# A change to a kernel

A Trainium2 kernel in raw Bass. Each change is traced through the code before it is run; then its result is given, and at the end why.

## The inputs

From the reference program:

~~~python
D_MODEL = 2048
BATCH = 1
SEQ = 256
DEPTH = 1
CTX_LEN = 256
GRID_W = 64
N_MIXERS = 3
MIXER_NA = 0
MIXER_GMLP = 1
MIXER_CONV = 2
NA_HEADS = 16
HEAD_DIM = D_MODEL // NA_HEADS
WIN_H = 8
WIN_W = 16
QROWS = 2
GM_WIDTH = 2 * D_MODEL
GM_GROUPS = 16
GM_GROUP_DIM = GM_WIDTH // GM_GROUPS
GM_CHUNK = 128
FFN_DIM = 5504
N_MOD = 6
EPS = 1e-6
H_A = 8
DQK_A = 128
DV_A = 256
D_A = H_A * DV_A
QK_A = H_A * DQK_A
CHUNK = 64
CONV_K = 4
H_B = 16
D_NOPE = 128
D_ROPE = 64
D_HQK = D_NOPE + D_ROPE
D_VB = 128
D_B = H_B * D_VB
Q_LORA = 512
KV_LORA = 512
Q_BLOCK = 128
ROPE_THETA = 10000.0
NEG_INF = -1e30
SPLIT_SIZES = (QK_A, QK_A, D_A, D_A, H_A, H_A, D_A, Q_LORA, KV_LORA, D_ROPE, D_B, D_MODEL, D_MODEL)
N_IN = sum(SPLIT_SIZES)
_drawn_inputs = setup_inputs
def setup_inputs(seed=0):
    out = dict(first_inputs(seed))
    for name, value in second_inputs(seed + 1).items():
        if name != "x":
            out[name + "_2"] = value
    return out
def setup_inputs(seed=0):
    import zlib
    import numpy as np
    out = dict(_drawn_inputs(seed))
    spreads = {}
    factors = {'norm_mix_g': 8.0,
     'b_ada': 2.739,
     'na_q_g': 8.0,
     'na_k_g': 8.0,
     'na_rpb': 8.0,
     'ffn_conv_b': 8.0,
     'norm_g_2': 8.0,
     'mlstm_norm_g_2': 8.0,
     'q_lat_g_2': 8.0,
     'kv_lat_g_2': 8.0,
     'q_norm_g_2': 8.0,
     'k_norm_g_2': 8.0}
    for name, (base, spread) in spreads.items():
        noise = np.random.default_rng([zlib.crc32(name.encode()), seed]).standard_normal(out[name].shape)
        drawn = base * np.exp(spread * noise) if base else spread * noise
        out[name] = __import__('jax').numpy.asarray(drawn.astype(out[name].dtype))
    for name, factor in factors.items():
        out[name] = (out[name] * factor).astype(out[name].dtype)
    return out
~~~

## The kernel

This version passes the check below. Parts that the changes do not touch are left out, as marked.

~~~python
import numpy as np
import concourse.bass as bass
import concourse.mybir as mybir
F32 = mybir.dt.float32
F32R = mybir.dt.float32r
I32 = mybir.dt.int32
ALU = mybir.AluOpType
ACT = mybir.ActivationFunctionType
AX = mybir.AxisListType.X
T = 256
D = 2048
KC = 16
# ... lines 13 to 15 left out
ADA_W = 1024
NRAW = 5
FIRST = (156, 160, 164, 168, 186, 195, 199, 203)
NCH = 8
AHEAD = ((0, 0, 4, 0, 4, 0, 0, 0), (0, 0, 0, 0, 8, 0, 0, 0)) + 5 * ((0, 0, 8, 0, 0, 0, 0, 0),) + (8 * (0,),)
NSPL = 3
# ... lines 22 to 42 left out
        self.engine, self.seen = engine, {}
    def wait_ge(self, sem, val):
        if val > self.seen.get(id(sem), 0):
            self.seen[id(sem)] = val
            self.engine.wait_ge(sem, val)
class Chain:
    def __init__(self, sem):
        self.sem, self.n = sem, 0
    def up(self):
        self.n += 1
        return 1
def mat_tiles(w, segs, k0=0, nk=KC):
    width = sum(s[1] for s in segs)
    step = max(1, 1024 // width)
# ... lines 57 to 71 left out
    def add(name, g, w, segs, k0=0, nk=KC):
# ... lines 73 to 115 left out
        self.opens, self.closes, self.first, self.last = opens, closes, first, last
# ... lines 117 to 119 left out
        self.of = {(name, g): p for p, (name, g, *_) in enumerate(self.prods)}
# ... lines 121 to 123 left out
        up0 = sum(len(p[4]) for p in self.prods[self.of["up", 0]:self.of["down0", 0]])
# ... lines 125 to 129 left out
        late = [t for n in (3, 4, 2) for half in range(2) for t in ada_tiles(n * D + half * ADA_W)]
        plan += qkv[:20] + weave(qkv[20:], late)
        plan += rest[:n_wo]
        last = [t for c in range(5 * D, 6 * D, ADA_W) for t in ada_tiles(c)]
        up = rest[n_wo:n_wo + up0]
# ... lines 135 to 140 left out
        for at in (self.mat_at, self.ada_at, self.chunk_at):
# ... lines 142 to 145 left out
        self.landed, count, before = [], [0] * slots, [None] * slots
# ... lines 147 to 153 left out
        self.steps, self.at, m, self.tile0 = [], {}, 0, []
# ... lines 155 to 182 left out
        self.side = [[] for _ in self.steps]
        self.order, self.use = {}, {}
# ... lines 185 to 194 left out
    def put(self, where, plus, job, key, phase, uses=0):
        self.side[self.at[where] + plus].append((job, key, phase, uses))
# ... lines 197 to 207 left out
def schedule():
    P = Program()
# ... lines 210 to 212 left out
    for phase in range(3):
        P.put(("norm", 9, 0), 0, "rx", 0, phase)
    def mods(at, ch):
        for phase in range(2):
            for z in "xc":
                P.put(at, 0, "mod", (z, ch), phase)
    at = ("chunk", 7, 0)
    P.put(at, 0, "rows", 0, 0)
    for phase in (3, 4):
        P.put(at, 0, "rx", 0, phase)
    P.put(at, 0, "split_hi", 0, 0)
    for phase in (1, 2):
# ... lines 225 to 234 left out
        last = c == NCH - 1
# ... lines 236 to 253 left out
    at = ("early", NCH - 1, 7)
# ... lines 255 to 259 left out
        nxt, late = (("k", g, 0) if g > 1 else ("q", g + 1, 0)), 7 if g == 2 else 0
# ... lines 261 to 265 left out
        at, plus, to, at_mul = places.get(g, (("v", g, 0), (3, 3, 5, 8, 8), ("v", g, 0), (12, 13) if g == 2 else (11, 13)))
        for phase, n in enumerate(plus):
# ... lines 268 to 271 left out
        after = ("q", g + 1, 0) if g < 7 else ("wo", 0, 0)
        if g > 1:
            P.put(after, 0, "v_out", g, 0)
        plus = ((3, 4, 5, 6, 8, 9, 17, 18, 20, 21), (23, 24, 25, 26, 27, 28, 35, 36, 38, 39))
# ... lines 276 to 285 left out
    for s, step in enumerate(P.steps):
# ... lines 287 to 297 left out
    def turned(name, g, at, plus):
        P.put(at, plus, "turned", (name, g), 0, 1)
        P.put(at, plus + 1, "turned", (name, g), 1)
    def residual(name, nxt, plus, norm):
        for g in range(4):
            at, n = ((name, g + 1, 0), plus) if g < 3 else (nxt, 0 if norm else plus)
# ... lines 304 to 330 stand in the diff
    residual("down1", ("tail2", 0, 0), 0, "h")
    for i in range(8):
        if i < 6:
            turned("xh", i, ("down1", i // 2 + 1, 0), 6 + 3 * (i % 2))
        else:
# ... lines 336 to 342 stand in the diff
    for phase, n in ((0, 0), (1, 4), (2, 5), (5, 7), (6, 9), (3, 12), (4, 13)):
        P.put(("mqk", 0, 0), n, "small", 0, phase, phase in (1, 3))
    for z, nxt in enumerate((("lat", 1, 0), ("small", 0, 0))):
        for phase in range(2):
# ... lines 347 to 355 left out
        after = ("mqk", g + 1, 0) if g < 3 else ("sig", 0, 0)
# ... lines 357 to 362 left out
    after = {x: seq[i + 1] for i, x in enumerate(seq[:-1])}
# ... lines 364 to 366 left out
        nxt = (*after[x], 0)
# ... lines 368 to 394 left out
    for g in range(4):
        nxt = ("wb", g + 1, 0) if g < 3 else ("wout", 0, 0)
        P.put(nxt, 0, "wb_out", g, 0)
        for i in range(2):
            turned("y", 2 * g + i, nxt, 4 + 2 * i)
        P.put(("wout", g + 1, 0) if g < 3 else ("end", 0, 0), 0, "out", g, 0)
    P.count()
# ... lines 402 to 408 stand in the diff
        "lat1_hi", "m_centre", "m_qk", "m_a", "m_e", "m_den", "m_sq", "m_r", "qr_sq", "q_rope",
        "qn_sq", "kn_sq", "q_tok", "k_tok", "l_max", "l_exp", "l_sum", "gated", "ha_hi", "ob_hi",
        "rrow", "m_conv", "mv_ones", "grow", "zeros", "y_part", "y", "y_hi", "xo")
def build(nc, I, out):
    P = schedule()
    plan, steps = P.plan, P.steps
    base = 16512
    def at(name, shape, dt, kb):
        return nc.alloc_sbuf_tensor_at(name, shape, dt, offset=base + int(kb * KB))
    S = {n: nc.alloc_semaphore("s_" + n) for n in SEMS}
# ... lines 419 to 421 left out
    wh = [at(f"wh{i}", [128, 1024], F32R, 20 + 4 * i) for i in range(NSPL)]
    wl = [at(f"wl{i}", [128, 1024], F32R, 32 + 4 * i) for i in range(NSPL)]
    X = at("X", [128, KC, T], F32, 44)
    XT = at("XT", [128, 2, D], F32, 44)
    ada_acc = [at(f"ada_acc{i}", [128, ADA_W], F32, 60 + 4 * i) for i in range(2)]
    AHL = {w: at(f"AHL_{w}", [128, 2, ADA_W], F32R, kb) for w, kb in (("wo", 116), ("down0", 166))}
# ... lines 428 to 430 left out
    used = [68]
    def const(name, shape, dt=F32):
# ... lines 433 to 437 left out
    ident = const("ident", [128, 128])
    ones = const("ones", [128, 128])
    means = const("means", [128, 7])
    sel = const("sel", [128, 2])
# ... lines 442 to 447 left out
    MOD = const("MOD", [128, 6, KC])
# ... lines 449 to 454 left out
    g2 = const("g2", [128, KC])
# ... lines 456 to 468 left out
    RQ = const("RQ", [128, 2, 8])
# ... lines 470 to 472 left out
    xsq = const("xsq", [128, 2, 4])
    xss = const("xss", [128, 2])
    xr = const("xr", [128, 2])
# ... lines 476 to 478 left out
    A1 = const("A1", [128, 2, KC])
# ... lines 480 to 484 left out
    XC = at("XC", [128, KC, T], F32, 140)
# ... lines 486 to 501 left out
    EV = [at(f"EV{i}", [128, 2, T], F32, kb) for i, kb in enumerate((178, 66, 172, 192))]
    padt = at("padt", [120, 2, 128], F32, 192)
    rpbt = at("rpbt", [120, 2, 31], F32, 194)
# ... lines 505 to 513 stand in the diff
    CA = [at(f"CA{i}", [128, 2, T], F32, 154 + 2 * i) for i in range(2)]
    UP = [at(f"UP{i}", [128, 2, T], F32, 158 + 2 * i) for i in range(2)]
    CE = [at(f"CE{i}", [128, T], F32, 162 + i) for i in range(2)]
    HHL = at("HHL", [128, 2, KC, T], F32R, 76)
# ... lines 518 to 549 left out
    RROW = at("RROW", [128, T], F32, 178)
# ... lines 551 to 553 left out
    GA = at("GA", [128, 2, D], F32, 108)
    GB = at("GB", [128, 2, D], F32, 124)
    PG = [nc.alloc_psum_tensor(f"PG{i}", [128, 2, 512], F32) for i in range(2)]
    PS = [nc.alloc_psum_tensor(f"PS{i}", [128, 512], F32) for i in range(NB)]
# ... lines 558 to 565 stand in the diff
        return P.use[job, key, phase] + more
    def emptying(u):
        return S[f"side{u % NB}"]
    def free(u):
        return emptying(u), u // NB + (u % NB < 3)
    def full(u):
        return S["side"], u + 1
    def emptied(u):
        return emptying(u), u // NB + 1 + (u % NB < 3)
    def nth(job, key, phase):
        return P.order[job, key, phase] + 1
    def turn(name, g):
        return g if name == "k" and g < 2 else P.of[name, g] + 1
    def out_sem(name, g):
        return S[f"out{turn(name, g) % 2}"]
# ... lines 581 to 584 left out
    def result(name, g):
        return PG[turn(name, g) % 2]
    def q_result(g):
        return result("q", g)[:, 0, :]
# ... lines 589 to 594 stand in the diff
    def q_squares(g):
        return ESQ[g] if g < 2 else SQ[0]
# ... lines 597 to 611 left out
        return a.rearrange("p (a n) -> p a n", a=2)
    def cols4(a, g):
# ... lines 614 to 630 stand in the diff
        return RX[:, T:2 * T] if z == "c" else RX[:, 0:T]
# ... lines 632 to 643 left out
        for z, dst, src in (("x", X, I["xT"]), ("c", XC, I["ctxT"])):
# ... lines 645 to 670 left out
    def gpsimd(po):
# ... lines 672 to 674 left out
        for dst, src in consts:
# ... lines 676 to 684 left out
        for h in range(16):
# ... lines 686 to 688 left out
            for half in range(2):
                src = bass.AP(pad_dram, (h * 15 + 5 - half) * 128, [[1, 64], [128, 6], [1, 64]])
# ... lines 691 to 696 left out
        w.wait_ge(*product_done("wo", 0))
        po.dma_start(XT[:, :, :], I["x"].rearrange("(j p) d -> p j d", p=128)).then_inc(S["xtload"], 16)
        w.wait_ge(*product_done("wo", 3))
        po.dma_start(GATE["down0"][:, :], I["b_gate"][1:2, :].to_broadcast([128, D])).then_inc(S["gbias"], 16)
# ... lines 701 to 706 stand in the diff
            po.tensor_tensor(CE[b][:, :], CE[b][:, :], CA[b][:, 1, :], ALU.mult).then_inc(S["glu"], 1)
        w.wait_ge(*product_done("small", 0))
        for b in range(2):
            po.memset(MV[b][:, :, :, T:T + 1], 1.0).then_inc(S["mv_ones"], 1)
# ... lines 711 to 729 left out
    def tensor(pe):
# ... lines 731 to 776 left out
        def operands(name, k):
# ... lines 778 to 783 left out
            if name == "wo":
# ... lines 785 to 791 stand in the diff
                return HID[:, 0, k, :], HID[:, 1, k, :]
            if name in ("qr", "qn", "v", "kn", "v2"):
                z = name in ("v2", "kn")
                w.wait_ge(*emptied(use("turned", (f"lat{int(z)}", k // 2), 0)))
# ... lines 796 to 799 left out
            if name == "wb":
                w.wait_ge(*emptied(use("turned", ("ob", k // 2), 0)))
                return WHL[:, 0, k, :], WHL[:, 1, k, :]
            if name == "wout":
                w.wait_ge(*emptied(use("turned", ("y", k // 2), 0)))
# ... lines 805 to 824 stand in the diff
                for j, to in enumerate(dst):
                    end = pe.matmul(to[:, 0:T], lo[:, 128 * j:128 * j + 128], xh, start=False, stop=step.last,
                                    skip_group_check=True)
# ... lines 828 to 846 left out
        def piece(job, key, phase):
# ... lines 848 to 904 left out
            elif (job, phase) == ("k_sum", 0):
                w.wait_ge(S["k_sq"], 2 * key + 2)
                w.wait_ge(*free(u))
                for n in range(4):
                    end = pe.matmul(ps[32 * n:32 * n + 32, 0:T], ones[:, 0:32],
                                    k_squares(key, n // 2)[:, T * (n % 2):T * (n % 2) + T], start=True, stop=True,
                                    skip_group_check=True)
                end.then_inc(S["side"], 1)
            elif (job, phase) == ("k_mul", 0):
# ... lines 914 to 917 left out
                for t in range(2):
                    for n in range(2):
                        end = pe.matmul(ps[:, T * t:T * t + T], SEL[:, 2 * j + t, :], KRL[:, n, :], start=t == 0 and n == 0,
                                        stop=n == 1, skip_group_check=True)
                end.then_inc(S["side"], 1)
# ... lines 923 to 936 stand in the diff
                if phase == 0:
                    w.wait_ge(*out_done("q", g))
                    w.wait_ge(S["k_lo"], h + 1)
                    for t in range(2):
                        w.wait_ge(*free(u + t))
                        to, cols = bank(u + t)[:, :], slice(128 * t, 128 * t + 128)
# ... lines 943 to 953 left out
                elif phase == 8:
                    w.wait_ge(*out_done("v", g))
                    for t in range(2):
                        w.wait_ge(*emptied(use("attn", h, 6, t)))
                    w.wait_ge(*free(u))
                    for kc in range(4):
                        end = pe.matmul(ps[:, 0:256], VB[b][:, kc, 128 * hh:128 * hh + 128], PT[:, kc, :], start=kc == 0,
# ... lines 961 to 967 stand in the diff
                                    start=n == 0, stop=n == 1, skip_group_check=True)
                end.then_inc(S["side"], 1)
# ... lines 970 to 1007 left out
            elif (job, phase) == ("turned", 0):
                name, i = key
                src = turns[name][0]
                if name in ("lat0", "lat1"):
                    w.wait_ge(S["lat_r"], int(name[3]) + 1)
                elif name == "ha":
                    w.wait_ge(S["gated"], P.order["gate", ("silu", i // 2), 1] + 1)
                elif name == "ob":
                    w.wait_ge(S["gated"], P.order["gate", ("out", i // 2), 1] + 1)
# ... lines 1017 to 1036 stand in the diff
                w.wait_ge(S["k_tok" if k_side else "q_tok"], key + 1)
                rope = KRH if k_side else QRR
                for i in range(2):
                    w.wait_ge(*free(u + i))
                    for hh in range(2):
                        for n in range(2):
                            c0 = T * hh + 128 * n
# ... lines 1044 to 1046 left out
                for i in range(2):
                    for n in range(2):
                        c0 = T * i + 128 * n
# ... lines 1050 to 1082 left out
        for s, step in enumerate(steps):
# ... lines 1084 to 1091 left out
    def scalar(ac):
# ... lines 1093 to 1105 left out
        def piece(job, key, phase):
# ... lines 1107 to 1127 left out
            elif (job, phase) == ("ada_red", 2):
# ... lines 1129 to 1134 left out
                ac.activation(AHL["wo" if key < 6 else "down0"][:, 0, :], ada_acc[key % 2][:, :],
                              ACT.Copy).then_inc(S["ada_hi"], 1)
            elif job == "square":
                z, g = key
# ... lines 1139 to 1152 stand in the diff
                w.wait_ge(S["mod_t"], n + 1)
                ac.activation(mod_to(z, ch)[0], MT[n % 6][:, :], ACT.Identity, bias=shift(z, ch)).then_inc(S["mod_hi"], 1)
            elif (job, phase) == ("q_out", 0):
# ... lines 1156 to 1159 left out
                ps = q_result(g).rearrange("p (a n) -> p a n", n=64)
# ... lines 1161 to 1204 left out
            elif job == "attn":
                h, g = key, key // 2
                hh, b = h % 2, g % 2
                for t in range(2):
# ... lines 1209 to 1217 left out
                    elif phase == 7:
# ... lines 1219 to 1222 left out
                        ac.activation(rev(PT, 128 * t, [[1024, 128], [256, 4], [64, 2]]),
                                      bank(u)[:, :].rearrange("p (a c n) -> p a c n", a=4, c=2),
                                      ACT.Copy).then_inc(emptying(u), 1)
                if phase == 9:
                    u = use("attn", h, 8)
                    w.wait_ge(*full(u))
# ... lines 1229 to 1236 stand in the diff
                g, b = key, key % 2
                if g == 0:
                    w.wait_ge(S["convw"], 32)
# ... lines 1240 to 1245 stand in the diff
                                        scale=fcw[:, ch, 1:2])
                end.then_inc(S["centre"], 1)
            elif (job, phase) == ("up_out", 5):
# ... lines 1249 to 1253 left out
            elif (job, phase) == ("up_out", 6):
                g, b = key, key % 2
                if g >= 22:
                    w.wait_ge(*product_done("down0", 3))
                w.wait_ge(S["glu"], g + 1)
                ac.activation(HID[:, 0, g % 22, :], CE[b][:, :], ACT.Copy).then_inc(S["h_hi"], 1)
            elif (job, phase) == ("rope", 0) and key < 2:
# ... lines 1261 to 1269 stand in the diff
                for n in range(2):
                    ac.activation(KR1[:, n, :], bank(u)[:, 64 * n:64 * n + 64], ACT.Square, accum_out=krs[:, n:n + 1])
                ac.activation(KRR[:, :, :], bank(u)[:, 0:128].rearrange("p (a n) -> p a n", a=2),
                              ACT.Copy).then_inc(emptying(u), 1)
# ... lines 1274 to 1291 left out
                end.then_inc(out_sem("lat", key), 1)
# ... lines 1293 to 1412 left out
            elif job == "mla":
# ... lines 1414 to 1431 left out
                elif phase == 8:
# ... lines 1433 to 1435 left out
                    for n in range(2):
                        c0 = 2 * (h % 2) + 1 - n
                        end = ac.activation(OB[:, n, 128 * h:128 * h + 128], bank(u)[:, 128 * n:128 * n + 128], ACT.Copy,
                                            scale=lsum[:, c0:c0 + 1])
                    end.then_inc(emptying(u), 1)
            elif (job, phase) == ("turned", 1):
                (name, i), u = key, use("turned", key, 0)
                dst, gain = turns[name][1], turns[name][3]
                if name == "ha":
                    w.wait_ge(*emptied(use("mla", 15, 7)))
                elif name == "ob":
                    w.wait_ge(*product_done("mixb", 3))
                elif name == "xh":
                    w.wait_ge(*product_done("up", 42))
# ... lines 1450 to 1470 stand in the diff
                    for ch in range(2):
                        end = ac.activation(dst[:, 0, 2 * i + ch, :], bank(u)[:, T * ch:T * ch + T], ACT.Copy,
                                            scale=gain[:, 2 * i + ch:2 * i + ch + 1])
                end.then_inc(S[name + "_hi"], 1)
# ... lines 1475 to 1479 left out
        for s, step in enumerate(steps):
# ... lines 1481 to 1484 left out
    def vector(dv):
# ... lines 1486 to 1514 left out
                    dv.tensor_tensor(wl[n % NSPL][:, 0:x], src, wh[n % NSPL][:, 0:x], ALU.subtract).then_inc(S["lo"], 1)
                front[0] += 1
        def rsqrt(src, n, eps, sem=None, mean=1, to=None):
# ... lines 1518 to 1561 left out
        def piece(job, key, phase):
# ... lines 1563 to 1626 left out
            elif job == "norm":
# ... lines 1628 to 1632 left out
                rsqrt(xss[:, :], 2, 0.0, to=(xr[:, :], S["xr"], n))
            elif job == "presum":
                w.wait_ge(S["xsq"], 4 * P.order["norm", key, 0] + 3)
# ... lines 1636 to 1646 stand in the diff
                if n >= 6:
                    w.wait_ge(S["mod_lo"], n - 5)
                w.wait_ge(S["rx"], 1)
                w.wait_ge(S["gain"], ch // 2 + 1)
                src = (XC if z == "c" else X)[:, ch, :]
# ... lines 1652 to 1654 left out
            elif (job, phase) == ("mod", 1):
                z, ch = key
# ... lines 1657 to 1706 left out
                dv.tensor_tensor(KRL[:, 1, :], KY[:, :], KRL[:, 0, :], ALU.subtract).then_inc(S["k_rl"], 1)
# ... lines 1708 to 1717 left out
                dv.tensor_tensor(KL[g % 2][:, j, :], KBf[g % 2][:, j, :], KH[:, j, :], ALU.subtract).then_inc(S["k_lo"], 1)
# ... lines 1719 to 1751 left out
            elif job == "res":
# ... lines 1753 to 1760 left out
                dv.tensor_tensor(RTMP[:, 0, :], result(name, g)[:, 0, :], gate, ALU.mult).then_inc(c.sem, c.up())
                dv.tensor_tensor(RTMP[:, 1, :], result(name, g)[:, 1, :], gate, ALU.mult).then_inc(out_sem(name, g), 1)
                for j in range(2):
                    w.wait_ge(*((c.sem, c.n) if j == 0 else out_done(name, g)))
# ... lines 1765 to 1771 stand in the diff
                g, b, z = key, key % 2, phase - 3
                ch, u, dst = g + 43 * z, UP[b][:, z, :], CA[b][:, z, :]
# ... lines 1774 to 1786 left out
            elif (job, phase) == ("rope", 0):
# ... lines 1788 to 1819 left out
                src = ang_
                for part in TURN:
# ... lines 1822 to 1824 left out
                    src = t_
# ... lines 1826 to 1828 left out
                dv.tensor_scalar(t_, t_, -3.1415925, None, ALU.max).then_inc(S["rope"], 1)
# ... lines 1830 to 1836 stand in the diff
                w.wait_ge(c.sem, c.n)
                dv.tensor_scalar(gates[:, 0, :], gates[:, 0, :], gb[:, 0:1], None, ALU.add)
                dv.tensor_scalar(gates[:, 1, :], gates[:, 1, :], gb[:, 1:2], None,
                                 ALU.add).then_inc(out_sem("small", 0), 1)
# ... lines 1841 to 1877 left out
            elif (job, phase) == ("lat", 1):
                w.wait_ge(S["lat_sq"], key + 1)
                y = rsqrt(lss[:, 2 * key:2 * key + 2], 2, EPS, mean=512)
                dv.tensor_tensor(LTMP[:, :, :], LTMP[:, :, :], y.unsqueeze(2).to_broadcast([128, 2, 512]),
                                 ALU.mult).then_inc(S["lat_r"], 1)
# ... lines 1883 to 1889 stand in the diff
                dv.tensor_tensor(MU[b][:, :, :], result("mqk", g)[:, :, :].rearrange("p a (c n) -> p (a c) n", c=2),
                                 RROW[:, :].unsqueeze(1).to_broadcast([128, 4, T]), ALU.mult).then_inc(out_sem("mqk", g), 1)
            elif job == "m_conv" and 1 <= phase <= 2:
                g, b = key, key % 2
                pair = (2 * phase - 2, 2 * phase - 1)
                for k in (2, 1, 0):
                    d, before = 3 - k, c.n
                    for n, j in enumerate(pair):
                        ch = 8 * (j // 2) + 2 * g + j % 2
# ... lines 1899 to 1990 left out
            elif job == "mla":
# ... lines 1992 to 2009 left out
                elif phase == 4:
                    w.wait_ge(S["l_exp"], h + 1)
                    if h >= 2:
                        w.wait_ge(*emptied(use("mla", h - 2, 7)))
                    c0 = 2 * (h % 2)
                    dv.reciprocal(lsum[:, c0:c0 + 2], s1[:, 10:12]).then_inc(S["l_sum"], 1)
# ... lines 2016 to 2039 stand in the diff
                        end = dv.scalar_tensor_tensor(out=dst[:, 1, k, :], in0=src, scalar=gain[:, k:k + 1],
                                                      in1=dst[:, 0, k, :], op0=ALU.mult, op1=ALU.subtract)
                if gain is None:
# ... lines 2043 to 2081 left out
            dv.tensor_scalar(g, g, n ** -0.5, None, ALU.mult).then_inc(S["scales"], 1)
        for s, step in enumerate(steps):
# ... lines 2084 to 2148 left out
~~~

## The check

Each version is built for the chip and then run in the instruction-level simulator with its race detector on. The run must end, and the outputs must be finite and agree with the reference within bounds. A version can fail by a data race, a semaphore race, a deadlock, NaN or inf, wrong values, a read of memory that it has not written, or a refusal by the build. The simulator fills memory that was never written with NaN and refuses most reads of bytes that still belong to an earlier tile.

## Change 1, to the kernel above

~~~diff
--- before.py
+++ after.py
@@ -304,27 +304,29 @@
             P.put(at, n, "res", (name, g), 0)
             if norm:
                 late = 2 if norm == "h" else 0
-                P.put(("lat", 0, 0) if norm == "h" and g == 3 else at, n + late, "square", (norm, g), 0)
+                last = ("lat", 0, 0) if norm == "h" else ("up", 0, 0)
+                P.put(last if g == 3 else at, n + late, "square", (norm, g), 0)
                 if g == 2:
                     P.put(at, n + late + 3, "presum", norm, 0)
-    def normed(z, at, nxt):
-        P.put(at, 0, "warm", z, 0)
-        P.put(at, 0, "norm", z, 0)
-        for i in range(3):
-            P.put(at, 0, "scale", (z, i), 0)
-        for i, n in enumerate((-1, -1, -1, 0, 2, 4, 6, 8)):
-            where, plus = (at, 0) if n < 0 else (nxt, n)
-            P.put(where, plus, "turned", ("x" + z, i), 0, 2 if i == 0 else 1)
-            P.put(where, plus, "turned", ("x" + z, i), 1)
-            if i < 5:
-                P.put(where, plus, "scale", (z, i + 3), 0)
     residual("wo", ("tail", 0, 0), 8, "f")
     P.put(("wo", 2, 8), 0, "gain", "f", 0)
-    normed("f", ("tail", 0, 0), ("up", 0, 0))
+    for phase in range(2):
+        P.put(("wo", 2, 9), 0, "shift_f", 0, phase)
+    for i, (where, plus) in enumerate(((("wo", 2, 0), 10), (("wo", 2, 0), 12), (("wo", 3, 0), 0), (("wo", 3, 0), 2),
+                                       (("wo", 3, 0), 11), (("wo", 3, 0), 13), (("up", 0, 0), 3), (("up", 0, 0), 5))):
+        turned("xf", i, where, plus)
+    P.put(("up", 0, 0), 1, "norm", "f", 0)
+    for phase in range(2):
+        P.put(("up", 0, 0), 4 + phase, "rrow", "f", phase, phase == 0)
+    fin = [P.at["up", 0, 6 + 10 * k // 12] if k < 12 else P.at["up", 2, k - 12] for k in range(KC)]
+    for k in range(KC):
+        P.side[fin[k]] += [("fin", k, phase, 0) for phase in range(2)]
+    for k in range(KC):
+        P.side[fin[k] + 1].append(("fin", k, 2, 0))
     for g in range(43):
         nxt = ("down0", 0, 0) if g == 21 else ("down1", 0, 0) if g == 42 else ("up", max(g + 1, 2), 0)
         for phase in range(2):
-            P.put(("up", g if g > 1 else 0, KC - 1), 0, "up_out", g, phase)
+            P.put(("up", g if g > 1 else 0, KC - 1 - (g == 0)), 0, "up_out", g, phase)
         for phase, n in ((2, 0), (3, 1), (4, 2), (5, 8), (6, 12), (7, 14)):
             P.put(nxt, n + (g == 1), "up_out", g, phase)
     residual("down0", ("up", 22, 0), 1, None)
@@ -336,7 +338,7 @@
             turned("xh", i, ("lat", 0, 0), 2 * i - 10)
     P.put(("lat", 0, 12), 0, "norm", "h", 0)
     for phase in range(2):
-        P.put(("lat", 1, 4), phase, "rrow", 0, phase, phase == 0)
+        P.put(("lat", 1, 4), phase, "rrow", "h", phase, phase == 0)
     P.put(("down0", 0, 14), 0, "rope", 0, 0)
     P.put(("down0", 1, 14), 0, "rope", 1, 0)
     P.put(("down0", 2, 14), 0, "rope", 2, 0)
@@ -402,7 +404,7 @@
     return P
 SEMS = ("energy", "energy_row", "energy_sq", "rx", "rx_col", "rx_row", "early", "v_pe", "v_sum", "ada_sel", "ada_hi", "ada_lo", "cond", "const", "xload0", "xload1", "xload2", "xload3", "cload0", "cload1", "cload2", "cload3", "pad", "bias0", "bias1", "convw", "pos", "stored", "silu_c", "hi", "lo", "used",
         "ada_pe", "ada_dv", "ada_row", "side", "side0", "side1", "side2", "side3", "out0", "out1",
-        "dve", "act", "pool", "xtload", "gbias", "res", "xsq", "xr", "scaled0", "scaled1", "xf_hi", "xh_hi", "xlo", "sel", "k_r", "k_rh", "k_rl", "q_hi", "k_hi", "k_lo", "mod_t", "mod_hi", "mod_lo", "gain", "scales", "maxed", "exped", "weighed",
+        "dve", "act", "pool", "xtload", "gbias", "res", "xsq", "xr", "xf_hi", "xh_hi", "up0", "sh_hi", "sh_lo", "fin_p", "fin_d", "fin_hi", "fin_lo", "sel", "k_r", "k_rh", "k_rl", "q_hi", "k_hi", "k_lo", "mod_t", "mod_hi", "mod_lo", "gain", "scales", "maxed", "exped", "weighed",
         "o_hi", "biased", "masked", "l_mask", "q_sq", "k_sq", "rq",
         "centre", "gated_f", "glu", "u_hi", "conv", "h_hi", "h_lo",
         "rope", "tables", "kr_raw", "kr_tok", "kr_rot", "gate_a", "gate_b", "gate_d", "lat_sq", "lat_r", "lat0_hi",
@@ -505,9 +507,14 @@
     GATE = {"wo": at("G1", [128, D], F32, 108), "down0": at("G2", [128, D], F32, 192)}
     GATE["down1"] = GATE["down0"]
     RTMP = at("RTMP", [128, 2, 512], F32, 182)
-    HN = {"f": at("HNF", [128, 2, D], F32, 124), "h": at("HNH", [128, 2, D], F32, 166)}
-    MTF = [at(f"MTF{i}", [128, 2, T], F32, 186 + 2 * i) for i in range(2)]
+    XSQ = {"f": at("XSQF", [128, 2, 512], F32, 134), "h": at("XSQH", [128, 2, 512], F32, 166)}
+    HS = at("HS", [128, KC, T + 2], F32R, 116)
+    UL = [at(f"UL{k}", [128, T], F32R, (172 if k < 10 else 176 if k < 12 else 128) + k) for k in range(KC)]
+    RROWF = at("RROWF", [128, T], F32, 189)
+    WS = [at(f"WS{i}", [128, 2], F32, 190 + i / 8) for i in range(2)]
+    MTU = [at(f"MTU{i}", [128, T], F32, 144 + i) for i in range(4)]
     FHL = at("FHL", [128, KC, 2, T], F32R, 76)
+    XA = at("XA", [128, KC, 2, T], F32, 76)
     HID = at("HID", [128, 2, 22, T], F32R, 108)
     fcw = at("fcw", [128, 86, 3], F32, 152)
     fcb = at("fcb", [128, 86], F32, 153.25)
@@ -558,8 +565,7 @@
     PX = PS[3]
     pad_dram = nc.dram_tensor("pad_rpb", [16 * 15 * 128 + 256], F32)
     def xready(z, k):
-        u = use("turned", ("x" + z, k // 2), 0)
-        return emptied(u + k) if z == "f" and k < 2 else emptied(u)
+        return emptied(use("turned", ("x" + z, k // 2), 0))
     def bank(u):
         return PS[u % NB]
     def use(job, key, phase, more=0):
@@ -589,6 +595,8 @@
     def product_done(name, g):
         if name == "k" and g < 2:
             return S["early"], g + 1
+        if (name, g) == ("up", 0):
+            return S["up0"], 1
         return S["used"], P.done(name, g)
     def v_full(c, j):
         return (S["v_pe"], 3 * c + j + 1) if j < 3 else (S["used"], 2 * c + 2)
@@ -614,17 +622,17 @@
         return a[:, :, 512 * g:512 * g + 512]
     turns = {"lat0": (LTMP, LAT[:, 0, :, :, :], "lat0", glat[:, 0, :]), "lat1": (LTMP, LAT[:, 1, :, :, :], "lat1", glat[:, 1, :]),
              "ha": (HA, VHL, "ha", mg), "ob": (OB, WHL, "ob", None), "y": (GA, VHL, "y", None),
-             "xf": (HN["f"], FHL[:, :, :, :].rearrange("p k a t -> p a k t"), "f", A1[:, 0, :]), "xh": (XT, HHL, "h", g2)}
+             "xf": (XT, None, "f", A1[:, 0, :]), "xh": (XT, HHL, "h", g2)}
     def rev(tile, off, dims):
         return bass.AP(tile, off + 63, dims + [[-1, 64]])
     def raw_of(i):
         t = plan[i]
         return raw[P.slot[i]][:, 0:t[3] * sum(s[1] for s in t[4])]
-    def weights(step):
+    def weights(step, c=None):
         t = P.prods[step.p][4][step.m - P.tile0[step.p]]
         n = sum(s[1] for s in t[4])
-        m = step.m % NSPL
-        return (x[m][:, step.c * n:step.c * n + n] for x in (wh, wl))
+        m, c = step.m % NSPL, step.c if c is None else c
+        return (x[m][:, c * n:c * n + n] for x in (wh, wl))
     def norm_source(z, j):
         return (XC if z == "c" else X)[:, 4 * j:4 * j + 4, :]
     def rx(z):
@@ -701,6 +709,12 @@
         po.dma_start(posi[:, :], I["positions"]).then_inc(S["pos"], 16)
         po.dma_start(fcw[:, :, :], I["ffn_cw"]).then_inc(S["convw"], 16)
         po.dma_start(fcb[:, :], I["ffn_cb"]).then_inc(S["convw"], 16)
+        w.wait_ge(*emptied(use("rrow", "f", 0)))
+        for k in range(0, KC, 2):
+            w.wait_ge(*xready("f", k))
+            if k >= 4:
+                w.wait_ge(S["fin_lo"], k - 3)
+            po.tensor_tensor(MTU[k % 4][:, :], XA[:, k, 1, :], RROWF[:, :], ALU.mult).then_inc(S["fin_p"], 1)
         for g in range(43):
             b = g % 2
             w.wait_ge(S["gated_f"], g + 1)
@@ -785,7 +799,7 @@
                 w.wait_ge(*emptied(use("attn", k, 8)))
                 return OHL[:, 0, k, :], OHL[:, 1, k, :]
             if name == "up":
-                w.wait_ge(*xready("f", k))
+                w.wait_ge(S["fin_lo"], k + 1)
                 return FHL[:, k, 0, :], FHL[:, k, 1, :]
             if name in ("down0", "down1"):
                 w.wait_ge(S["h_lo"], k + 22 * (name == "down1") + 1)
@@ -805,20 +819,43 @@
                 return VHL[:, 0, k, :], VHL[:, 1, k, :]
             w.wait_ge(*xready("h", k))
             return HHL[:, 0, k, :], HHL[:, 1, k, :]
+        def first_up(step):
+            t = turn("up", 0)
+            if step.opens:
+                w.wait_ge(S["lo"], step.m + 1)
+            if step.k < 2:
+                w.wait_ge(S["sh_lo"], 1)
+                w.wait_ge(S[f"out{(t + step.k) % 2}"], (t + step.k) // 2)
+            if step.k in (0, 1, KC - 2, KC - 1):
+                todo = [(step.k - step.c + c, c, j) for c in range(2) for j in (step.c, step.c + 2)]
+            else:
+                todo = [(step.k, step.c, j) for j in range(4)]
+            for k, c, j in todo:
+                w.wait_ge(*xready("f", k))
+                hi, lo = (x[:, 128 * j:128 * j + 128] for x in weights(step, c))
+                to = PG[(t + j % 2) % 2][:, j // 2, :]
+                pe.matmul(to[:, 0:T + 2], hi, HS[:, k, :], start=k == 0, stop=False, skip_group_check=True)
+                pe.matmul(to[:, 0:T], hi, UL[k][:, :], start=False, stop=False, skip_group_check=True)
+                end = pe.matmul(to[:, 0:T + 2], lo, HS[:, k, :], start=False, stop=k == KC - 1, skip_group_check=True)
+            if step.k == KC - 2:
+                end.then_inc(S["up0"], 1)
+            if step.closes:
+                end.then_inc(S["used"], 1)
         def product(step):
             name, g, k0, nk, tiles = P.prods[step.p]
+            if (name, g) == ("up", 0):
+                first_up(step)
+                return
             t = turn(name, g)
             ps = PG[t % 2]
             if step.opens:
                 w.wait_ge(S["lo"], step.m + 1)
             if step.first:
                 w.wait_ge(S[f"out{t % 2}"], t // 2)
-                if (name, g) == ("up", 0):
-                    w.wait_ge(S[f"out{(t + 1) % 2}"], (t + 1) // 2)
             xh, xl = operands(name, step.k)
             hi, lo = weights(step)
             if name == "up":
-                dst = [PG[(t + j % 2) % 2][:, j // 2, :] if g == 0 else ps[:, j, :] for j in range(hi.shape[1] // 128)]
+                dst = [ps[:, j, :] for j in range(hi.shape[1] // 128)]
                 for j, to in enumerate(dst):
                     pe.matmul(to, hi[:, 128 * j:128 * j + 128], flat(FHL[:, step.k, :, :]), start=step.first, stop=False,
                               skip_group_check=True)
@@ -923,14 +960,6 @@
             elif job == "warm" and key == "s":
                 for n in range(16):
                     pe.matmul(PX[:, 0:128], ones[:, :], ones[:, :], start=True, stop=True)
-            elif job == "warm":
-                p = P.of["up" if key == "f" else "lat", 0]
-                t = p + 1
-                m = P.tile0[p]
-                w.wait_ge(S["lo"], m + 1)
-                w.wait_ge(S[f"out{t % 2}"], t // 2)
-                for n in range(28):
-                    pe.matmul(PG[t % 2][:, 0, :], wh[m % NSPL][:, 0:128], wh[m % NSPL][:, 0:512], start=True, stop=True)
             elif job == "attn":
                 h, g = key, key // 2
                 hh, b = h % 2, g % 2
@@ -961,7 +990,7 @@
                                         stop=kc == 3)
                     end.then_inc(S["side"], 1)
             elif (job, phase) == ("rrow", 0):
-                w.wait_ge(S["xr"], nth("norm", "h", 0))
+                w.wait_ge(S["xr"], nth("norm", key, 0))
                 w.wait_ge(*free(u))
                 for n in range(2):
                     end = pe.matmul(ps[:, 128 * n:128 * n + 128], per_token(n).to_broadcast([128, 128]), ident[:, :],
@@ -1017,20 +1046,14 @@
                 elif name == "xh":
                     w.wait_ge(S["res"], 2 * P.order["res", ("down1", i // 2), 0] + 2)
                 elif name == "xf":
-                    for n in range(2):
-                        w.wait_ge(S[f"scaled{n}"], nth("scale", (name[1], i), 0))
+                    w.wait_ge(S["res"], 2 * P.order["res", ("wo", i // 2), 0] + 2)
                 else:
                     w.wait_ge(S["y"], 2 * (i // 2) + 2)
                 w.wait_ge(*free(u))
-                apart = name == "xf" and i == 0
                 for ch in range(2):
-                    if apart and ch:
-                        end.then_inc(S["side"], 1)
-                        w.wait_ge(*free(u + 1))
-                    v, o = (u + ch, 0) if apart else (u, T * ch)
                     for n in range(2):
-                        c0 = 128 * (2 * i + ch)
-                        end = pe.transpose(bank(v)[:, o + 128 * n:o + 128 * n + 128], src[:, n, c0:c0 + 128], ident[:, :])
+                        c0, o = 128 * (2 * i + ch), T * ch
+                        end = pe.transpose(bank(u)[:, o + 128 * n:o + 128 * n + 128], src[:, n, c0:c0 + 128], ident[:, :])
                 end.then_inc(S["side"], 1)
             elif (job, phase) in (("qn_out", 2), ("kn_out", 2)):
                 k_side = job == "kn_out"
@@ -1139,14 +1162,17 @@
                 n = P.order["res", ("wo" if z == "f" else "down1", g), 0]
                 for j in range(2):
                     w.wait_ge(S["res"], 2 * n + j + 1)
-                    end = ac.activation(cols4(HN[z], g)[:, j, :], cols4(XT, g)[:, j, :], ACT.Square,
+                    end = ac.activation(XSQ[z][:, j, :], cols4(XT, g)[:, j, :], ACT.Square,
                                         accum_out=xsq[:, j, g:g + 1])
                 end.then_inc(S["xsq"], 1)
-            elif job == "scale":
-                z, i = key
-                w.wait_ge(S["xr"], nth("norm", z, 0))
-                ac.activation(HN[z][:, 0, T * i:T * i + T], XT[:, 0, T * i:T * i + T], ACT.Copy,
-                              scale=xr[:, 0:1]).then_inc(S["scaled0"], 1)
+            elif (job, phase) == ("shift_f", 0):
+                w.wait_ge(S["gain"], NCH + 1)
+                w.wait_ge(*full(use("ada_red", 5, 0, 1)))
+                ac.activation(HS[:, :, T:T + 1], MOD[:, 3, :].unsqueeze(2), ACT.Copy).then_inc(S["sh_hi"], 1)
+            elif (job, phase) == ("fin", 1):
+                w.wait_ge(*((S["fin_d"], key // 2 + 1) if key % 2 else (S["fin_p"], key // 2 + 1)))
+                ac.activation(FHL[:, key, 0, :], MTU[key % 4][:, :], ACT.Identity,
+                              bias=MOD[:, 3, key:key + 1]).then_inc(S["fin_hi"], 1)
             elif (job, phase) == ("mod", 0):
                 z, ch = key
                 n = P.order[job, key, 0]
@@ -1229,8 +1255,9 @@
                     ac.activation(OHL[:, 0, h, :], bank(u)[:, 0:256], ACT.Copy).then_inc(S["o_hi"], 1)
             elif (job, phase) == ("up_out", 0):
                 g, b = key, key % 2
-                if g >= 2:
-                    w.wait_ge(S["conv"], g - 1)
+                if g < 2:
+                    return
+                w.wait_ge(S["conv"], g - 1)
                 w.wait_ge(*product_done("up", g))
                 ac.activation(UP[b][:, :, :], result("up", g)[:, :, 0:T], ACT.Copy).then_inc(S["u_hi"], 1)
             elif (job, phase) == ("up_out", 2):
@@ -1240,6 +1267,11 @@
                 if g >= 2:
                     w.wait_ge(S["glu"], g - 1)
                 w.wait_ge(*out_done("up", g))
+                if g < 2:
+                    for z in range(2):
+                        ac.activation(UP[b][:, z, :], UP[b][:, z, :], ACT.Identity,
+                                      bias=WS[b][:, z:z + 1]).then_inc(c.sem, c.up())
+                    w.wait_ge(c.sem, c.n)
                 for z in range(2):
                     ch = g + 43 * z
                     end = ac.activation(CA[b][:, z, :], UP[b][:, z, :], ACT.Identity, bias=fcb[:, ch:ch + 1],
@@ -1261,9 +1293,9 @@
                 w.wait_ge(S["rope"], 2 * key + 1)
                 ac.activation(CSN[key][:, :, :], turn_[:, :, :], ACT.Sin).then_inc(S["rope"], 1)
             elif (job, phase) == ("rrow", 1):
-                u = use("rrow", 0, 0)
+                u = use("rrow", key, 0)
                 w.wait_ge(*full(u))
-                ac.activation(RROW[:, :], bank(u)[:, 0:T], ACT.Copy).then_inc(emptying(u), 1)
+                ac.activation((RROWF if key == "f" else RROW)[:, :], bank(u)[:, 0:T], ACT.Copy).then_inc(emptying(u), 1)
             elif (job, phase) == ("small", 2):
                 u = use("small", 0, 1)
                 w.wait_ge(*full(u))
@@ -1450,21 +1482,10 @@
                 elif name == "y":
                     w.wait_ge(*product_done("wa", 3))
                 w.wait_ge(*full(u))
-                if name == "xf" and i == 0:
-                    w.wait_ge(S["gain"], NCH + 1)
-                    for k in range(2):
-                        w.wait_ge(*full(u + k))
-                        end = ac.activation(dst[:, 0, k, :], bank(u + k)[:, 0:T], ACT.Identity, scale=gain[:, k:k + 1],
-                                            bias=MOD[:, 3, k:k + 1])
-                        if k == 0:
-                            end.then_inc(S["xlo"], 1)
-                elif name == "xf":
-                    if i >= 2:
-                        w.wait_ge(*emptied(use("turned", ("xf", i - 2), 0, int(i == 2))))
-                    for n, to in enumerate((dst[:, 0, 2 * i, :], dst[:, 0, 2 * i + 1, :], MTF[i % 2][:, 0, :])):
-                        k = 2 * i + n % 2
-                        end = ac.activation(to, bank(u)[:, T * (n % 2):T * (n % 2) + T], ACT.Identity,
-                                            scale=gain[:, k:k + 1], bias=MOD[:, 3, k:k + 1])
+                if name == "xf":
+                    for ch in range(2):
+                        k = 2 * i + ch
+                        end = ac.activation(HS[:, k, 0:T], bank(u)[:, T * ch:T * ch + T], ACT.Copy, scale=gain[:, k:k + 1])
                 elif gain is None:
                     end = ac.activation(dst[:, 0, 2 * i:2 * i + 2, :], two(bank(u)[:, :]), ACT.Copy)
                 else:
@@ -1636,11 +1657,20 @@
                 dv.tensor_reduce(xss[:, :], xsq[:, :, 0:3], AX, ALU.add).then_inc(c.sem, c.up())
                 w.wait_ge(c.sem, c.n)
                 dv.tensor_scalar(xss[:, :], xss[:, :], 1.0 / D, EPS, ALU.mult, ALU.add).then_inc(c.sem, c.up())
-            elif job == "scale":
-                z, i = key
-                w.wait_ge(S["xr"], nth("norm", z, 0))
-                dv.tensor_scalar(HN[z][:, 1, T * i:T * i + T], XT[:, 1, T * i:T * i + T], xr[:, 1:2], None,
-                                 ALU.mult).then_inc(S["scaled1"], 1)
+            elif (job, phase) == ("shift_f", 1):
+                w.wait_ge(S["sh_hi"], 1)
+                dv.tensor_tensor(HS[:, :, T + 1:T + 2], MOD[:, 3, :].unsqueeze(2), HS[:, :, T:T + 1],
+                                 ALU.subtract).then_inc(S["sh_lo"], 1)
+            elif (job, phase) == ("fin", 0) and key % 2:
+                w.wait_ge(*emptied(use("rrow", "f", 0)))
+                w.wait_ge(*xready("f", key))
+                if key >= 4:
+                    w.wait_ge(S["fin_lo"], key - 3)
+                dv.tensor_tensor(MTU[key % 4][:, :], XA[:, key, 1, :], RROWF[:, :], ALU.mult).then_inc(S["fin_d"], 1)
+            elif (job, phase) == ("fin", 2):
+                w.wait_ge(S["fin_hi"], key + 1)
+                dv.scalar_tensor_tensor(out=FHL[:, key, 1, :], in0=MTU[key % 4][:, :], scalar=MOD[:, 3, key:key + 1],
+                                        in1=FHL[:, key, 0, :], op0=ALU.add, op1=ALU.subtract).then_inc(S["fin_lo"], 1)
             elif (job, phase) == ("mod", 0):
                 z, ch = key
                 n = P.order[job, key, 0]
@@ -1765,7 +1795,13 @@
                     dv.tensor_tensor(x[:, j, :], RTMP[:, j, :], x[:, j, :], ALU.add).then_inc(S["res"], 1)
             elif (job, phase) == ("up_out", 1):
                 g, b = key, key % 2
-                w.wait_ge(S["u_hi"], g + 1)
+                if g < 2:
+                    w.wait_ge(*product_done("up", g))
+                    dv.tensor_reduce(WS[b][:, :], result("up", g)[:, :, T:T + 2], AX, ALU.add)
+                    dv.tensor_tensor(UP[b][:, :, :], result("up", g)[:, :, 0:T],
+                                     RROWF[:, :].unsqueeze(1).to_broadcast([128, 2, T]), ALU.mult).then_inc(out_sem("up", g), 1)
+                    return
+                w.wait_ge(S["u_hi"], g - 1)
                 dv.tensor_tensor(UP[b][:, :, :], result("up", g)[:, :, T:2 * T], UP[b][:, :, :],
                                  ALU.add).then_inc(out_sem("up", g), 1)
             elif job == "up_out" and phase in (3, 4):
@@ -1830,7 +1866,7 @@
             elif (job, phase) == ("small", 0):
                 ps = result("small", 0)
                 w.wait_ge(*product_done("small", 0))
-                w.wait_ge(*emptied(use("rrow", 0, 0)))
+                w.wait_ge(*emptied(use("rrow", "h", 0)))
                 dv.tensor_tensor(KRF[:, :], ps[0:64, 0, 0:T], RROW[0:64, :], ALU.mult).then_inc(S["kr_raw"], 1)
                 dv.tensor_tensor(gates[:, 0, :], ps[64:72, 0, 0:T], RROW[64:72, :], ALU.mult)
                 dv.tensor_tensor(gates[:, 1, :], ps[96:104, 0, 0:T], RROW[96:104, :], ALU.mult).then_inc(c.sem, c.up())
@@ -1883,7 +1919,7 @@
             elif (job, phase) == ("m_conv", 6):
                 g, b = key, key % 2
                 w.wait_ge(*product_done("mqk", g))
-                w.wait_ge(*emptied(use("rrow", 0, 0)))
+                w.wait_ge(*emptied(use("rrow", "h", 0)))
                 w.wait_ge(*full(use("ada_red", 7, 0, 1)))
                 if g >= 2:
                     w.wait_ge(S["m_centre"], 4 * g - 4)
@@ -2016,24 +2052,20 @@
             elif (job, phase) == ("turned", 1):
                 (name, i), u = key, use("turned", key, 0)
                 _, dst, _, gain = turns[name]
-                if name == "xf" and i == 0:
-                    for k in range(2):
-                        w.wait_ge(*((S["xlo"], 1) if k == 0 else (S[name + "_hi"], 1)))
-                        dv.tensor_scalar(MTF[0][:, k, :], bank(u + k)[:, 0:T], gain[:, k:k + 1], MOD[:, 3, k:k + 1],
-                                         ALU.mult, ALU.add).then_inc(c.sem, c.up())
-                        w.wait_ge(c.sem, c.n)
-                        dv.tensor_tensor(dst[:, 1, k, :], MTF[0][:, k, :], dst[:, 0, k, :],
-                                         ALU.subtract).then_inc(emptying(u + k), 1)
+                if name == "xf":
+                    w.wait_ge(*full(u))
+                    for ch in range(2):
+                        k = 2 * i + ch
+                        dv.tensor_scalar(XA[:, k, 1, :], bank(u)[:, T * ch:T * ch + T], gain[:, k:k + 1], None,
+                                         ALU.mult).then_inc(c.sem, c.up())
+                    w.wait_ge(c.sem, c.n)
+                    w.wait_ge(S["xf_hi"], i + 1)
+                    for ch in range(2):
+                        k = 2 * i + ch
+                        end = dv.tensor_tensor(UL[k][:, :], XA[:, k, 1, :], HS[:, k, 0:T], ALU.subtract)
+                    end.then_inc(emptying(u), 1)
                     return
                 w.wait_ge(S[name + "_hi"], i + 1)
-                if name == "xf":
-                    k = 2 * i + 1
-                    dv.tensor_scalar(MTF[i % 2][:, 1, :], bank(u)[:, T:2 * T], gain[:, k:k + 1], MOD[:, 3, k:k + 1], ALU.mult,
-                                     ALU.add).then_inc(c.sem, c.up())
-                    w.wait_ge(c.sem, c.n)
-                    dv.tensor_tensor(dst[:, 1, 2 * i:2 * i + 2, :], MTF[i % 2][:, :, :], dst[:, 0, 2 * i:2 * i + 2, :],
-                                     ALU.subtract).then_inc(emptying(u), 1)
-                    return
                 for ch in range(2):
                     k, src = 2 * i + ch, bank(u)[:, T * ch:T * ch + T]
                     if gain is not None:
~~~

### Trace

1. The hunks in order.
- Schedule: `normed("f")` removed; `shift_f`, eight `turned("xf", i)`, `norm`/`rrow` "f" and `fin` jobs added; `up_out` phases 0 and 1 for g = 0 one step earlier; `rrow` key 0 becomes "h".
- `SEMS`: `scaled0`, `scaled1`, `xlo` out; `up0`, `sh_hi`, `sh_lo`, `fin_p`, `fin_d`, `fin_hi`, `fin_lo` in.
- SBUF: `XSQ`, `HS`, `UL`, `RROWF`, `WS`, `MTU`, `XA` new; `HN`, `MTF` gone.
- `xready` simplified; `product_done("up", 0)` is `up0`; `turns["xf"]` reads `XT`; `weights` takes `c`.
- GpSimd: even-k products into `MTU`.
- TensorE: `up` operands wait on `fin_lo`; `first_up`; `warm` f/h removed; `rrow`; `turned` waits on `res`.
- ScalarE: `square`, `shift_f`, `fin` 1, `up_out` 0 and 2, `rrow`, `turned` "xf" into `HS`.
- VectorE: `shift_f` 1, `fin` 0 and 2, `up_out` 1, `rrow` keys, `turned` "xf" into `XA` and `UL`.

2. The readers of `bank(u)` in `turned` "xf". TensorE phase 0 waits `free(u)`, transposes four blocks into `bank(u)` and increments `side`, which meets `full(u)`.
ScalarE phase 1 waits `w.wait_ge(*full(u))`, then reads `bank(u)[:, T * ch:T * ch + T]` for ch = 0, 1 into `HS[:, k, 0:T]`, and ends with `xf_hi`.
VectorE phase 1 waits `w.wait_ge(*full(u))`, then reads the same `bank(u)[:, T * ch:T * ch + T]` into `XA[:, k, 1, :]`. Its `w.wait_ge(S["xf_hi"], i + 1)` stands after those two reads.

3. Does anything order these two readers? In the removed code VectorE waited first: `xlo` or `xf_hi` for i = 0, and `w.wait_ge(S[name + "_hi"], i + 1)` for the other i, before touching the bank. The new branch returns above that common wait.
For i = 0, u0 = `use("turned", ("xf", 0), 0)`: both engines are released by `side` ≥ u0 + 1. VectorE has seen `xf_hi` 0. For i = 3 it has seen `xf_hi` ≥ 3 from trip 2, but ScalarE's read of this bank ends at 4. For i = 7 it has seen 7 and 8 is needed.
In the other direction ScalarE's "xf" branch has only `full(u)`; the old `emptied(...)` wait is removed, and `emptying(u)` is raised by VectorE only after `xf_hi`.
`PS[i]` is [128, 512] fp32, one 2 KiB bank, and both reads cover all 128 partitions. The Trainium skill, "PSUM — Partial Sum Buffer", states that two different engines on one bank and quadrant at once collide, a ScalarE read with a VectorE read included. The two reads are unordered on all eight trips: a PSUM bank conflict. The head of the VectorE `piece` is left out; the printed branches each carry their own waits.

4. Does a refusal at build come first? `HS` is [128, 16, 258] F32R, 16512 bytes, 116 to 132.125 KB. `UL[k]` is 172 to 182 for k < 10, 186 to 188 for k = 10, 11, and 140 to 144 for k ≥ 12. `WS` sits at 190 and 190.125 KB, 4-byte aligned. All lie below `GATE["down0"]` at 192, so the top of SBUF does not move. Four semaphores are added net.
`to[:, 0:T + 2]` is 258 fp32 columns, within one bank of 512. On F32R moving operands of 258 columns the Trainium skill does not say. GpSimd reads `XA` and `RROWF` and writes `MTU`, all SBUF, which is legal. `w` in `gpsimd` and `c` in `scalar` come from left-out lines.

5. Does `HS` overwrite `AHL["wo"]` (116 to 124 KB) too early? ScalarE wrote `AHL["wo"]` for `ada_red` keys below 6. `shift_f` 0 waits `full(use("ada_red", 5, 0, 1))` before writing column T. The `turned` writes come later in ScalarE's queue, at ("wo", 2, 0) + 10 against ("wo", 2, 9), so that wait covers them. The `ada_red` matmul lines are left out. `gain` ≥ NCH + 1 is waited in `shift_f` 0, which also covers ScalarE's later reads of `A1`.

6. `XA` aliases `FHL` at 76 to 108 KB. `XA[:, k, 1, :]` is written in `turned` i = k // 2. For i = 0 and 1 that happens during ("wo", 2), after only `res` of ("wo", 0). The `wo` products 2 and 3 still read `OHL`, whose address is left out, so that overlap cannot be decided. The same holds for `UL` at 172 to 182 against `EV` at 172 and 178, and for `UL` at 140 against `XC`: their last readers are not printed.
Later `fin` 2 overwrites `FHL[:, key, 1, :]`, the bytes of `XA[:, key, 1, :]`. It waits `fin_hi` ≥ key + 1, which follows `fin_p` or `fin_d`, raised by the reader of `XA`. That pair is ordered.

7. The `MTU` ring and counts. Key 0: GpSimd gives `fin_p` = 1 and ScalarE waits 0 // 2 + 1 = 1. Key 1: `fin_d` = 1, waited as 1. Key 14 waits `fin_p` 8, key 15 waits `fin_d` 8. Key 4 rewrites `MTU[0]` after `fin_lo` ≥ 1, raised by key 0's last reader. On VectorE `fin` (5, 0) needs `fin_lo` ≥ 2, from (1, 2) at `fin[1] + 1` = step 7, while `fin[5]` = step 10: it is earlier in the queue. No cycle appears here.

8. `first_up`. At step k = 0, c = 0, `todo` is (0,0,0), (0,0,2), (1,1,0), (1,1,2), so j = 0, 2 go to `PG[t % 2]`, banks 0 and 1. Step 1 does j = 1, 3 into the other `PG`. Each bank gets `start` once, at k = 0, on the 258-column matmul. Steps 14 and 15 mirror this: step 14 finishes j = 0, 2 with `stop` at k = 15 and raises `up0`. `up_out` (0, 1) waits `up0` and reads `result("up", 0)`, while step 15 writes the other tensor. The `out` waits are (t + k) // 2 on parity t + k, as the removed wait had. This relies on two k per tile, which `step = 1024 // width` gives for a width of 512.

9. `up_out` for g < 2. `u_hi` now starts at g = 2, with value 1, and the wait `g - 1` = 1 matches. `tensor_reduce` into `WS[b]` carries no increment; the next VectorE instruction raises `out_sem`, and ScalarE reads `WS` after `out_done`. `RROWF` was waited through `emptied(use("rrow", "f", 0))` in `fin` (1, 0), earlier on VectorE. The value is r·(W·(gain·x)) + W·shift, the modulated norm, with `WS` as hi plus lo columns.

10. `XSQ[z][:, j, :]` is now rewritten by ScalarE for every g, and the `square` branch itself has only `res` waits. The data is unused, and successive writes are separated by `res` values from VectorE; whether VectorE knows the earlier square complete when it raises them is not traced here: a possible same-engine write-after-write report, first at ("f", 1).

11. Weighing. The finding of step 3 is structural: two engines read one PSUM bank, released by the same `full(u)`, with the ordering wait moved below the read. It is first met at `turned("xf", 0)` in ("wo", 2) and holds on every schedule. The aliasing in step 6 and the rewrite in step 10 are possible only, and could also be data races. No deadlock or value fault was found. The forecast is a data race, a PSUM bank conflict between ScalarE and VectorE.

Verdict before the run: it fails with a data race (chance of passing: 27 in 100).

### Result

The version failed with a data race.

~~~text
PsumBankConflict: PSUM bank conflict (core 0): DVE READ(PS0) and the earlier Activation READ(PS0) both use PSUM bank 4, partitions 0-31, and nothing orders them: the earlier instruction is Activation instruction #370 and engine DVE is only synchronized with Activation instructions through #368.
Prior Instruction I-15745 : ACT Activation out=[dt.float32r@HS_171_set+258:[[4128, 128], [1, 256]]] in=[dt.float32@PS0_set+256:[[512, 128], [1, 256]], 0, dt.float32@A1_118_set+1:[[32, 128], [1, 1]], 0] func=ActivationFunctionType.Copy  update:S[s_xf_hi]++1
Current Instruction I-20508 : DVE TensorScalarPtr wait:S[s_side]>=121 out=[dt.float32@XA_196_set+256:[[8192, 128], [1, 256]]] in=[dt.float32@PS0_set:[[512, 128], [1, 256]], dt.float32@A1_118_set:[[32, 128], [1, 1]]] op0=AluOpType.mult reverse0=False op1=AluOpType.bypass reverse1=False apply_transpose=False is_tensor_scalar_addr=False is_scalar_tensor_tensor=False is_tensor_tensor_scan=False negate_second_output=False  update:S[s_dve]++1
~~~

## Trying a fix

Step 3 found this: `turned` ("xf", 0) has ScalarE's `s_xf_hi` read (#370) and VectorE's `XA` read in `PS0`, bank 4; VectorE is ordered only through #368. A repair is to put the `xf_hi` wait before VectorE's first bank read.

~~~diff
--- before.py
+++ after.py
@@ -2054,5 +2054,5 @@
                 _, dst, _, gain = turns[name]
                 if name == "xf":
-                    w.wait_ge(*full(u))
+                    w.wait_ge(S["xf_hi"], i + 1)
                     for ch in range(2):
                         k = 2 * i + ch
@@ -2060,5 +2060,4 @@
                                          ALU.mult).then_inc(c.sem, c.up())
                     w.wait_ge(c.sem, c.n)
-                    w.wait_ge(S["xf_hi"], i + 1)
                     for ch in range(2):
                         k = 2 * i + ch
~~~

`xf_hi` rises after both ScalarE reads, which follow `full(u)`, so all eight trips become ordered. The ScalarE "xf" branch waits for no product of its VectorE partner, so no cycle is added, and no count or space changes. The remaining risk is a fault hidden so far: `XA` or `UL` over tiles whose last readers are left out, or the new path of `first_up` and `fin`, which the run had likely not reached. Chance of passing: 70 in 100.

The patched version passed the check.

The run confirms that with the wait moved nothing else in the check fails, `XA`, `UL` and `first_up` included; the patched version was not run on a chip. The patch cures the fault. It gives up only the overlap of the two engines' reads of one bank, which is the fault itself, and keeps the rest of the change. The printed lines show no second place to mend. The forecast's "likely not reached" was a guess.

## Why change 1 failed

The rule comes from the Trainium skill, "PSUM — Partial Sum Buffer": two engines may not be on one bank and quadrant at once, read against read and disjoint columns included. Before the change, VectorE waited on `xlo` or `xf_hi` before it read the bank.

A chip would be harmed whenever the reads overlap: the page reports `PSUM_COLLISION`, status 1004, and mostly wrong data for colliding readers (not run).

The trace in hindsight. Step 3 decided it, by the real cause. Two placements were slightly off, without effect on the forecast. Step 5 put ScalarE's first `turned` write at ("wo", 2, 0) + 10, but `turned` puts phase 1 at `plus + 1`, so it is + 11. Step 6 said the writes to `XA` for i = 0 and 1 follow only `res` of ("wo", 0), but `res` of ("wo", 1), at ("wo", 2, 0) + 8, also stands before them in VectorE's queue. Step 4 was wrong that nothing is stated on F32R moving operands of 258 columns: the page "TensorE: Matmul & The Clock Gate" gives 128×512 as the largest moving operand for all dtypes, and 258 columns are within it. Steps 3, 4, 5 and 6 rested partly on left-out lines and said so; step 8 assumed two k per tile from the partly printed `mat_tiles`. The patched version changes only the wait, so it keeps the 258-column F32R matmuls, the `XA`, `UL` and `HS` aliasing (steps 5, 6) and the `XSQ` rewrite (step 10). The build and the simulator accept all of these; that settles nothing about the chip.

To carry over. When a change moves a wait in code where two engines access one PSUM bank in the same quadrant, check that the second engine's first access is ordered after the first engine's last one, for example by a semaphore which that last access raises. A shared wait on the producer does not keep two readers apart, and disjoint columns do not make their overlap safe.
